# A change to a kernel

A Trainium2 kernel in Tile. Each change is traced through the code before it is run; then its result is given, and at the end why.

## The inputs

From the reference program:

~~~python
D_MODEL = 1024
BATCH = 1
SEQ = 2048
DEPTH = 1
DEC_BATCH = 1
DEC_SEQ = 32
PAST_LEN = 2048
CHUNK = 64
Q_BLOCK = 128
MIX_W = D_MODEL
LRU_W = MIX_W // 2
LRU_HEADS = 8
LRU_BLK = LRU_W // LRU_HEADS
CONV_W = 4
LRU_C = 8.0
MLA_HEADS = 8
QK_NOPE = 64
QK_ROPE = 32
V_DIM = 64
Q_LORA = D_MODEL // 4
KV_LORA = D_MODEL // 8
MLA_W = MLA_HEADS * V_DIM
IN_COLS = 2 * LRU_W + Q_LORA + KV_LORA + QK_ROPE
D_FF = 4 * D_MODEL
ROPE_BASE = 10000.0
EPS = 1e-6
ATTN_SCALE = (QK_NOPE + QK_ROPE) ** -0.5
NEG_INF = -1e30
kernel_name = "hymba_rglru_mla_streaming_step"
_drawn_inputs = setup_inputs
def setup_inputs(seed: int = 0) -> dict:
    key = jax.random.key(seed)
    ks = jax.random.split(key, 32)
    f32 = jnp.float32
    def nrm(k, shape, scale):
        return jax.random.normal(k, shape, f32) * scale
    def gain(k, n):
        return 1.0 + 0.05 * jax.random.normal(k, (DEPTH, n), f32)
    a0 = jax.random.uniform(ks[31], (DEPTH, LRU_W), f32, 0.9, 0.999)
    return {
        "x_prompt": nrm(ks[0], (BATCH, SEQ, D_MODEL), 1.0),
        "x_sample": nrm(ks[1], (DEC_BATCH, DEC_SEQ, D_MODEL), 1.0),
        "cache_ckv": nrm(ks[2], (DEPTH, DEC_BATCH, PAST_LEN, KV_LORA), 1.0),
        "cache_krope": nrm(ks[3], (DEPTH, DEC_BATCH, PAST_LEN, QK_ROPE), 0.5),
        "state_lru_h": nrm(ks[4], (DEPTH, DEC_BATCH, LRU_W), 0.5),
        "state_conv": nrm(ks[5], (DEPTH, DEC_BATCH, CONV_W - 1, LRU_W), 0.5),
        "norm_pre_mix": gain(ks[6], D_MODEL),
        "norm_post_mix": gain(ks[7], D_MODEL),
        "norm_pre_mlp": gain(ks[8], D_MODEL),
        "norm_post_mlp": gain(ks[9], D_MODEL),
        "w_in": nrm(ks[10], (DEPTH, D_MODEL, IN_COLS), D_MODEL ** -0.5),
        "conv_w": nrm(ks[11], (DEPTH, CONV_W, LRU_W), 0.5),
        "conv_b": nrm(ks[12], (DEPTH, LRU_W), 0.02),
        "lru_w_a": nrm(ks[13], (DEPTH, LRU_HEADS, LRU_BLK, LRU_BLK), LRU_BLK ** -0.5),
        "lru_b_a": nrm(ks[14], (DEPTH, LRU_W), 0.02),
        "lru_w_i": nrm(ks[15], (DEPTH, LRU_HEADS, LRU_BLK, LRU_BLK), LRU_BLK ** -0.5),
        "lru_b_i": nrm(ks[16], (DEPTH, LRU_W), 0.02),
        "lru_lambda": jnp.log(a0) - jnp.log1p(-a0),
        "q_norm": gain(ks[17], Q_LORA),
        "w_uq": nrm(ks[18], (DEPTH, Q_LORA, MLA_HEADS, QK_NOPE + QK_ROPE), Q_LORA ** -0.5),
        "kv_norm": gain(ks[19], KV_LORA),
        "w_ukv": nrm(ks[20], (DEPTH, KV_LORA, MLA_HEADS, QK_NOPE + V_DIM), KV_LORA ** -0.5),
        "w_out": nrm(ks[21], (DEPTH, MIX_W, D_MODEL), MIX_W ** -0.5),
        "w_up": nrm(ks[22], (DEPTH, D_MODEL, D_FF), D_MODEL ** -0.5),
        "w_down": nrm(ks[23], (DEPTH, D_FF, D_MODEL), D_FF ** -0.5),
    }
def setup_inputs(seed=0):
    import zlib
    import numpy as np
    out = dict(_drawn_inputs(seed))
    spreads = {}
    factors = {'cache_krope': 2.836, 'lru_b_a': 8.0, 'lru_b_i': 6.486, 'q_norm': 5.787}
    for name, (base, spread) in spreads.items():
        noise = np.random.default_rng([zlib.crc32(name.encode()), seed]).standard_normal(out[name].shape)
        drawn = base * np.exp(spread * noise) if base else spread * noise
        out[name] = __import__('jax').numpy.asarray(drawn.astype(out[name].dtype))
    for name, factor in factors.items():
        out[name] = (out[name] * factor).astype(out[name].dtype)
    return out
~~~

## The kernel

This version passes the check below. Parts that the changes do not touch are left out, as marked.

~~~python
from contextlib import ExitStack
import numpy as np
import concourse.bass as bass
import concourse.tile as tile
from concourse import mybir
F32 = mybir.dt.float32
F32R = mybir.dt.float32r
BF16 = mybir.dt.bfloat16
AF = mybir.ActivationFunctionType
ALU = mybir.AluOpType
AX = mybir.AxisListType
PSUM = bass.MemoryType.PSUM
DRAM = bass.MemoryType.DRAM
D = 1024
KD = 8
LRU = 512
G = 4
NQ = 256
NKV = 128
NR = 32
HEADS = 8
NOPE = 64
FF = 4096
KF = 32
S = 32
EPS = 1e-6
SCALE = float((NOPE + NR) ** -0.5)
NEG = -1e30
TB = 256
# ... lines 30 to 34 left out
    rows = np.concatenate([c, c, -s, s], axis=1).astype(np.float32)
    return np.ascontiguousarray(rows)
def host_layout(**inp):
# ... lines 38 to 64 left out
        axis=1,
# ... lines 66 to 89 left out
    kr = f["cache_krope"][0, 0].T
    a["krope_t"] = np.concatenate([kr, kr], axis=0)
    rows = rope_consts(n, past)
    a["rope_rows"] = rows
# ... lines 94 to 99 stand in the diff
        self.nt = n_prompt // 128
        self.nb = n_prompt // TB
        self.ntok = n_prompt + S
    def pool(self, ctx, name, bufs, space=None):
        kw = {"reuse_waits": "tile"} if space is None else {"space": space}
        if space is PSUM:
            kw["reuse_waits"] = "tile"
        return ctx.enter_context(self.tc.tile_pool(name=name, bufs=bufs, **kw))
    def split(self, hi, lo, src, he, le):
        nc = self.nc
        if he is nc.scalar:
            nc.scalar.activation(out=hi, in_=src, func=AF.Copy)
        elif he is nc.gpsimd:
            nc.gpsimd.tensor_scalar(out=hi, in0=src, scalar1=1.0, scalar2=0.0, op0=ALU.mult, op1=ALU.add)
        else:
            nc.vector.tensor_copy(out=hi, in_=src)
        le.tensor_sub(lo, src, hi.bitcast(F32))
    def mm3(self, out, ah, al, bh, bl, first, last):
        mm = self.nc.tensor.matmul
        mm(out=out, lhsT=ah, rhs=bh, start=first, stop=False)
        mm(out=out, lhsT=ah, rhs=bl, start=False, stop=False)
        mm(out=out, lhsT=al, rhs=bh, start=False, stop=last)
# ... lines 122 to 126 left out
    def consts(self, ctx):
        nc, A = self.nc, self.A
# ... lines 129 to 133 left out
        self.g_pre = c[:, 0:8]
        self.g_mlp = c[:, 8:16]
        self.conv_w = lambda w, g: c[:, 16 + 4 * w + g : 17 + 4 * w + g]
        self.conv_b = c[:, 32:36]
        self.b_a = c[:, 36:40]
        self.b_i = c[:, 40:44]
# ... lines 140 to 145 stand in the diff
        self.ident = p.tile([128, 128], F32, name="ident")
        from concourse.masks import make_identity
        make_identity(nc, self.ident)
        self.rstd = p.tile([128, self.nt + 1], F32, name="rstd")
        self.dram = self.pool(ctx, "dram", 1, DRAM)
        self.ylru_d = self.dram.tile([LRU, self.ntok], F32, name="ylru_d")
        self.o_d = self.dram.tile([LRU, self.ntok], F32, name="o_d")
        self.lat_d = self.dram.tile([self.nt // 4, 128, 4, 512], F32, name="lat_d")
# ... lines 154 to 157 left out
    def front(self):
        nc, A, O = self.nc, self.A, self.O
        C = NQ + NKV + NR
        xpad = TB + S + 4
        with ExitStack() as ctx:
# ... lines 163 to 173 left out
            wa_hi = wp.tile([128, 8, KD, 128], F32R, name="wa_hi")
            wa_lo = wp.tile([128, 8, KD, 128], F32R, name="wa_lo")
            whi = wb.tile([128, KD, C], F32R, name="whi")
            wlo = wb.tile([128, KD, C], F32R, name="wlo")
            wg_hi = wb.tile([128, 2 * G, 128], F32R, name="wg_hi")
            wg_lo = wb.tile([128, 2 * G, 128], F32R, name="wg_lo")
# ... lines 180 to 206 left out
            def stats(b):
                n = size(b)
                rps = pr.tile([128, TB + S], F32, name="rps")
                for t in range((n + 127) // 128):
                    m = min(128, n - t * 128)
                    i = 2 * b + t
                    xr = rp.tile([128, D], F32, name="xrow_t", tag="xr")
                    src = A["x_rows"][i * 128 : i * 128 + 128] if m == 128 else A["xs_rows"]
                    nc.sync.dma_start(out=xr[:m], in_=src)
                    ss = t2.tile([128, 1], F32, name="ss", tag="ss")
                    nc.scalar.activation(out=xr[:m], in_=xr[:m], func=AF.Square, accum_out=ss[:m])
                    self.rsqrt_mean(self.rstd[:m, i : i + 1], ss[:m], D)
                    rb = t2.tile([128, 128], F32, name="rb", tag="rb")
                    nc.vector.tensor_copy(out=rb[:m], in_=self.rstd[:m, i : i + 1].to_broadcast([m, 128]))
                    nc.tensor.matmul(
                        out=rps[:, t * 128 : t * 128 + m], lhsT=rb[:m], rhs=self.ident[:m, :m], start=True, stop=True
                    )
                r = t2.tile([128, TB + S], F32, name="r_all", tag="r_all")
# ... lines 225 to 248 stand in the diff
                    nc.sync.dma_start(out=raw, in_=A["w_b"][:, 2 * q : 2 * q + 2])
                    for k in range(2):
                        kk = 2 * q + k
# ... lines 252 to 258 stand in the diff
                nc.sync.dma_start(out=g_kv, in_=A["g_rows"][:, 3 * D :].to_broadcast([128, NKV]))
            def latents(i, o, xh, xlo, sp_t):
                m = 128 if i < self.nt else S
                rope = t2.tile([128, 2 * NR], F32, name="rope", tag="rope")
                nc.sync.dma_start(out=rope[:m], in_=A["rope_rows"][i * 128 : i * 128 + m])
# ... lines 264 to 314 left out
                rg = tp.tile([128, G, xpad], F32, name="rg", tag="rg")
                ig = tp.tile([128, G, xpad], F32, name="ig", tag="ig")
                for i, (dst, bias) in enumerate(((rg, self.b_a), (ig, self.b_i))):
                    for g in range(G):
                        ps = pg.tile([128, 512], F32, name="psg", tag="psg")
# ... lines 320 to 364 left out
            late = []
# ... lines 366 to 368 left out
            for b in range(self.nb):
                end = b == self.nb - 1
                n = size(b)
                w = TB + (S + 3 if end else 0)
                we = w + (w % 2)
                if b == 0:
# ... lines 375 to 381 stand in the diff
                xl = t2.tile([128, G, 3 + xpad], F32, name="xl", tag="xl")
                if b == 0:
                    nc.vector.memset(xl[:, :, 0:3], 0.0)
                else:
                    nc.vector.tensor_copy(out=xl[:, :, 0:3], in_=xl_prev[:, :, TB : TB + 3])
                if end:
# ... lines 388 to 409 stand in the diff
                            nc.vector.tensor_mul(xl[:, m, TB + 6 : TB + 6 + S], ps[:, TB:n], r_all[:, TB:n])
                        g = m
                        if g == 0:
                            xc = tp.tile([128, G, xpad], F32, name="xc", tag="xc")
# ... lines 414 to 417 left out
                        for k in range(1, 4):
                            nc.vector.scalar_tensor_tensor(
                                out=xc[:, g, :w], in0=xl[:, g, k : k + w], scalar=self.conv_w(k, g),
                                in1=xc[:, g, :w], op0=ALU.mult, op1=ALU.add,
                            )
                    else:
# ... lines 424 to 429 stand in the diff
                if we > w:
                    nc.vector.memset(xc[:, :, w:we], 0.0)
                xch = tp.tile([128, G, xpad], F32R, name="xch", tag="xch")
                xcl = tp.tile([128, G, xpad], F32R, name="xcl", tag="xcl")
                self.split(xch[:, :, :we], xcl[:, :, :we], xc[:, :, :we], nc.gpsimd, nc.vector)
# ... lines 435 to 446 left out
    def alloc_mla(self, ctx):
        n = self.n
        p = self.pool(ctx, "mla", 1)
        self.kv_hi = p.tile([128, n], F32R, name="kv_hi")
        self.kv_lo = p.tile([128, n], F32R, name="kv_lo")
        self.k_hi = [p.tile([128, n], F32R, name=f"k_hi{s}") for s in range(3)]
        self.k_lo = [p.tile([128, n], F32R, name=f"k_lo{s}") for s in range(3)]
        self.cq_hi = p.tile([128, 2, n + S], F32R, name="cq_hi")
        self.cq_lo = p.tile([128, 2, n + S], F32R, name="cq_lo")
    def attn(self):
        nc, A, O = self.nc, self.A, self.O
# ... lines 458 to 472 stand in the diff
            raw = w2.tile([128, HEADS * NOPE], F32, name="uraw", tag="uraw", bufs=1)
            uk_hi = wp.tile([128, HEADS * NOPE], F32R, name="uk_hi")
            uk_lo = wp.tile([128, HEADS * NOPE], F32R, name="uk_lo")
            uv_hi = wp.tile([128, HEADS * NOPE], F32R, name="uv_hi")
            uv_lo = wp.tile([128, HEADS * NOPE], F32R, name="uv_lo")
            nc.sync.dma_start(out=raw, in_=A["w_uk"])
            self.split(uk_hi, uk_lo, raw, nc.gpsimd, nc.vector)
            raw = w2.tile([128, HEADS * NOPE], F32, name="uraw", tag="uraw", bufs=1)
            nc.sync.dma_start(out=raw, in_=A["w_uv"])
            self.split(uv_hi, uv_lo, raw, nc.gpsimd, nc.vector)
            sel = wp.tile([1, 128], BF16, name="sel")
            nc.vector.memset(sel[:, :64], 1.0)
# ... lines 485 to 491 stand in the diff
                nc.vector.memset(h[:, :128].bitcast(F32), 0.0)
                nc.vector.memset(l[:, :128].bitcast(F32), 0.0)
                dgt.append((h, l))
# ... lines 495 to 523 stand in the diff
                nc.sync.dma_start(out=raw, in_=A["w_uq"][h])
# ... lines 525 to 531 stand in the diff
            def gen_q(h, b):
                hi, lo = wq[h]
                t = slice(b, b + QB)
                ps = ps_g.tile([128, QB], F32, name="psq", tag="psg")
                for k in range(2):
                    self.mm3(ps, hi[:, k], lo[:, k], self.cq_hi[:, k, t], self.cq_lo[:, k, t], k == 0, k == 1)
                tab = q1.tile([128, QB], F32, name="tab", tag="tab")
                nc.sync.dma_start(out=tab[64:], in_=A["rope_t"][:, t])
                qf = q1.tile([128, QB], F32, name="qf", tag="qf")
                nc.scalar.activation(out=qf[:64], in_=ps[:64], func=AF.Copy)
# ... lines 542 to 548 stand in the diff
                ps = ps_g.tile([128, QB], F32, name="psq", tag="psg")[:, :S]
                for k in range(2):
                    self.mm3(
                        ps, hi[:, k], lo[:, k], self.cq_hi[:, k, self.n :], self.cq_lo[:, k, self.n :], k == 0, k == 1
                    )
                tab = st.tile([128, S], F32, name="tab_s", tag="tab_s", bufs=1)
# ... lines 555 to 700 stand in the diff
        nkt = self.past // 128
        W = HEADS * S
        with ExitStack() as ctx:
            kp = self.pool(ctx, "sk", 1)
            t2 = self.pool(ctx, "st2", 2)
            pp = self.pool(ctx, "sp", 1)
            ps_s = self.pool(ctx, "ps_s", 2, PSUM)
            ps_t = self.pool(ctx, "ps_t", 2, PSUM)
            ps_o = self.pool(ctx, "ps_o", 1, PSUM)
            ps_g = self.pool(ctx, "ps_g", 1, PSUM)
# ... lines 711 to 757 left out
            for m in range(2):
# ... lines 759 to 763 left out
                for ci, (k0, k1) in enumerate(cuts):
                    np_ = 2 if k1 - k0 > 512 else 1
                    pl = (k1 - k0) // np_
                    ps = ps_s.tile([128, 2, 512], F32, name="pss", tag="pss")
                    for x in range(np_):
                        kc = slice(k0 + x * pl, k0 + x * pl + pl)
                        self.mm3(ps[:, x, :pl], ql_hi[:, mc], ql_lo[:, mc], kt_hi[:, kc], kt_lo[:, kc], True, False)
                        self.mm3(
                            ps[:, x, :pl], qr_hi[64:, mc], qr_lo[64:, mc], kr_hi[64:, kc], kr_lo[64:, kc], False, True
                        )
# ... lines 774 to 784 stand in the diff
                w = t2.tile([128, nch], F32, name="sw", tag="sw")
                f = t2.tile([128, nch], F32, name="sf", tag="sf")
                nc.vector.tensor_reduce(out=mn, in_=nm, axis=AX.X, op=ALU.min)
                nc.scalar.activation(out=e, in_=nm, func=AF.Exp, bias=mn, scale=-1.0)
                nc.vector.tensor_mul(w, e, ls)
# ... lines 790 to 798 left out
            po = ps_o.tile([128, W], F32, name="po", tag="po")
            for u in range(0, nkt + 1, 2):
                kks = [k for k in (u, u + 1) if k <= nkt]
                pt = ps_t.tile([128, 2, 2, 128], F32, name="ptp", tag="ptp")
                hi = t2.tile([128, 2, 256], F32R, name="pt_hi", tag="pt_hi")
                lo = t2.tile([128, 2, 256], F32R, name="pt_lo", tag="pt_lo")
# ... lines 805 to 820 left out
            pv = ps_g.tile([64, HEADS, S], F32, name="pv", tag="pq")
# ... lines 822 to 829 left out
        nc, A = self.nc, self.A
# ... lines 831 to 859 left out
                ps = pp.tile([128, 2, 512], F32, name="ps", tag="ps")
# ... lines 861 to 867 left out
                xr = tp.tile([128, D], F32, name="xr", tag="xr")
# ... lines 869 to 885 left out
    def mlp(self):
        nc, A, O = self.nc, self.A, self.O
# ... lines 888 to 892 left out
        TM = max(b - a for a, b in blocks)
        GF = 2
        with ExitStack() as ctx:
# ... lines 896 to 912 left out
            for a, b in blocks:
                T = b - a
# ... lines 915 to 922 left out
                    xr = rp.tile([128, D], F32, name="xr", tag="xr")
# ... lines 924 to 979 left out
                for i, m in tiles:
                    xr = rp.tile([128, D], F32, name="xr", tag="xr")
# ... lines 982 to 994 left out
                    nc.gpsimd.tensor_tensor(out=yo[:m], in0=yo[:m], in1=xr[:m], op=ALU.add)
                    nc.gpsimd.dma_start(out=O["y"][a + i : a + i + m], in_=yo[:m])
NEEDCTX = ("alloc_mla",)
E = mybir.EngineType
PE = E.PE
# ... lines 1000 to 1011 stand in the diff
Step.main_front = main_front
Step.main = main
def kernel(**inputs):
# ... lines 1015 to 1020 left out
    A = {k: nc.dram_tensor(k, v.shape, mybir.dt.from_np(v.dtype), kind="ExternalInput").ap() for k, v in arrays.items()}
# ... lines 1022 to 1024 left out
    O = {k: nc.dram_tensor(k, s, F32, kind="ExternalOutput").ap() for k, s in outs.items()}
# ... lines 1026 to 1038 left out
~~~

## The check

Each version is built for the chip and then run in the instruction-level simulator with its race detector on. The run must end, and the outputs must be finite and agree with the reference within bounds. A version can fail by a data race, a semaphore race, a deadlock, NaN or inf, wrong values, a read of memory that it has not written, or a refusal by the build. The simulator fills memory that was never written with NaN and refuses most reads of bytes that still belong to an earlier tile. Tile gives a tile its slot at its first write; tiles of one tag take their slots in the order in which the code first writes them, while other ready work may be reordered; a deadlock over slots is found when the kernel is built. The race detector takes semaphore waits and drains, with what follows from them, as order. Queue order serves between TensorE's matmuls and transposes, except in the row-tile case below; on another engine it does not order a compute instruction's write after an earlier compute instruction's read, whatever the distance. It also counts as data races, when nothing orders them, two engines on one PSUM bank and 32-partition quadrant, reads included; two matmuls from different row tiles of one tiling mode into one bank and quadrant; and two Pool instructions in which different Q7 cores both read or both write the same 16 partitions, the cores being counted from each operand's start partition. A wait on an engine's compute instruction covers its earlier compute instructions. Most reads of SBUF or PSUM bytes last written under another tensor's name are refused, padding included.

## Change 1, to the kernel above

~~~diff
--- before.py
+++ after.py
@@ -94,6 +94,8 @@
     a["rope_t"] = rows.T
     return {k: np.ascontiguousarray(v) for k, v in a.items()}
 class Step:
+    LEAD = 6000
+    AHEAD = 1
     def __init__(self, nc, tc, A, O, n_prompt, past):
         self.nc, self.tc, self.A, self.O = nc, tc, A, O
         self.n, self.past = n_prompt, past
@@ -140,6 +142,8 @@
         self.lam = c[:, 44:48]
         self.h0 = c[:, 48:52]
         self.g_q = c[:, 52:54]
+        self.g_qs = p.tile([128, 2], F32, name="g_qs")
+        nc.vector.tensor_scalar(out=self.g_qs, in0=self.g_q, scalar1=SCALE, scalar2=None, op0=ALU.mult)
         self.conv0 = c[:, 54:66].rearrange("p (g w) -> p g w", g=G)
         self.neg_half = p.tile([128, 1], F32, name="neg_half")
         nc.vector.memset(self.neg_half, -0.5)
@@ -225,24 +229,15 @@
                 nc.scalar.activation(out=r[:, :n], in_=rps[:, :n], func=AF.Copy)
                 return r
             def load_wa(m):
-                tags = ("rg", "xch") if m % 2 else ("ig", "xcl")
-                raw = tp.tile([128, KD, 128], F32, name="wa_raw_t", tag=tags[0])
+                raw = tp.tile([128, KD, 128], F32, name="wa_raw_t", tag=("ig", "rg", "xcl", "xch")[m % 4])
                 nc.sync.dma_start(out=raw, in_=A["w_a"][m])
-                if m < 2:
-                    for k in range(KD):
-                        g = self.g_pre[:, k : k + 1]
-                        nc.scalar.activation(out=wa_hi[:, m, k], in_=raw[:, k], func=AF.Copy, scale=g)
-                        nc.vector.scalar_tensor_tensor(
-                            out=wa_lo[:, m, k], in0=raw[:, k], scalar=g, in1=wa_hi[:, m, k].bitcast(F32),
-                            op0=ALU.mult, op1=ALU.subtract,
-                        )
-                    return
-                sc = tp.tile([128, KD, 128], F32, name="wa_sc", tag=tags[1])
-                nc.gpsimd.tensor_tensor(
-                    out=sc, in0=raw, in1=self.g_pre[:, :, None].to_broadcast([128, KD, 128]), op=ALU.mult
-                )
-                nc.scalar.activation(out=wa_hi[:, m], in_=sc, func=AF.Copy)
-                nc.vector.tensor_sub(wa_lo[:, m], sc, wa_hi[:, m].bitcast(F32))
+                for k in range(KD):
+                    g = self.g_pre[:, k : k + 1]
+                    nc.scalar.activation(out=wa_hi[:, m, k], in_=raw[:, k], func=AF.Copy, scale=g)
+                    nc.vector.scalar_tensor_tensor(
+                        out=wa_lo[:, m, k], in0=raw[:, k], scalar=g, in1=wa_hi[:, m, k].bitcast(F32),
+                        op0=ALU.mult, op1=ALU.subtract,
+                    )
             def load_wb():
                 for q in range(4):
                     raw = tp.tile([128, 2, C], F32, name="wraw", tag="rg" if q % 2 else "ig")
@@ -252,7 +247,7 @@
                         nc.scalar.activation(
                             out=whi[:, kk], in_=raw[:, k], func=AF.Copy, scale=self.g_pre[:, kk : kk + 1]
                         )
-                        nc.vector.scalar_tensor_tensor(
+                        nc.gpsimd.scalar_tensor_tensor(
                             out=wlo[:, kk], in0=raw[:, k], scalar=self.g_pre[:, kk : kk + 1],
                             in1=whi[:, kk].bitcast(F32), op0=ALU.mult, op1=ALU.subtract,
                         )
@@ -375,7 +370,7 @@
                     load_wa(0)
                     xh, xlo = load_x(0, 4)
                     load_wa(1)
-                    r_all = stats(0)
+                    r_all = None
                 else:
                     xh, xlo = nxt
                     r_all = r_next
@@ -388,22 +383,9 @@
                     nc.vector.tensor_copy(out=xl[:, :, TB + 3 : TB + 6], in_=self.conv0)
                 gt = None
                 xc = None
-                for m in range(8):
-                    if b == 0 and m >= 2:
-                        load_wa(m)
-                    if b == 0 and m == 7:
-                        load_wb()
-                        wg_raw = rp.tile([128, 2 * G, 128], F32, name="wg_raw", tag="xr")
-                        nc.sync.dma_start(out=wg_raw, in_=A["w_gate"].rearrange("p a g c -> p (a g) c"))
-                        self.split(wg_hi, wg_lo, wg_raw, nc.scalar, nc.vector)
-                    ps = pp.tile([128, 512], F32, name="ps", tag="ps")
-                    for k in range(KD):
-                        self.mm3(
-                            ps[:, :n], wa_hi[:, m, k], wa_lo[:, m, k], xh[:, k, :n], xlo[:, k, :n],
-                            k == 0, k == KD - 1,
-                        )
-                    if late and m == 0:
-                        late.pop(0)()
+                held = []
+                def evac(m, ps):
+                    nonlocal xc, gt
                     if m < 4:
                         nc.vector.tensor_mul(xl[:, m, 3 : 3 + TB], ps[:, :TB], r_all[:, :TB])
                         if end:
@@ -424,6 +406,29 @@
                         if m == 4:
                             gt = tp.tile([128, G, xpad], F32, name="gt", tag="gt")
                         nc.vector.tensor_mul(gt[:, m - 4, :n], ps[:, :n], r_all[:, :n])
+                for m in range(8):
+                    if b == 0 and m >= 2:
+                        load_wa(m)
+                    if b == 0 and m == 7:
+                        load_wb()
+                        wg_raw = rp.tile([128, 2 * G, 128], F32, name="wg_raw", tag="xr")
+                        nc.sync.dma_start(out=wg_raw, in_=A["w_gate"].rearrange("p a g c -> p (a g) c"))
+                        self.split(wg_hi, wg_lo, wg_raw, nc.scalar, nc.vector)
+                    ps = pp.tile([128, 512], F32, name="ps", tag="ps")
+                    for k in range(KD):
+                        self.mm3(
+                            ps[:, :n], wa_hi[:, m, k], wa_lo[:, m, k], xh[:, k, :n], xlo[:, k, :n],
+                            k == 0, k == KD - 1,
+                        )
+                    if late and m == 0:
+                        late.pop(0)()
+                    held.append((m, ps))
+                    if r_all is None and m == 2:
+                        r_all = stats(0)
+                    if r_all is not None:
+                        for x in held:
+                            evac(*x)
+                        held.clear()
                 xl_prev = xl
                 if not end:
                     nxt = load_x(b + 1)
@@ -458,15 +463,15 @@
         with ExitStack() as ctx:
             wp = self.pool(ctx, "aw", 1)
             w2 = self.pool(ctx, "aw2", 2)
-            vp = self.pool(ctx, "v", self.nt)
+            vp = self.pool(ctx, "v", 1)
             qp = self.pool(ctx, "q", 2)
             q1 = self.pool(ctx, "q1", 1)
-            pp = self.pool(ctx, "p", 6)
+            pp = self.pool(ctx, "p", 12)
             ptp = self.pool(ctx, "pt", 2)
             dg = self.pool(ctx, "dg", 1)
             st = self.pool(ctx, "st", 6)
             op = self.pool(ctx, "o", 2)
-            ps_s = self.pool(ctx, "ps_s", 2, PSUM)
+            ps_s = self.pool(ctx, "ps_s", 4, PSUM)
             ps_t = self.pool(ctx, "ps_t", 2, PSUM)
             ps_o = self.pool(ctx, "ps_o", 1, PSUM)
             ps_g = self.pool(ctx, "ps_g", 1, PSUM)
@@ -485,7 +490,7 @@
             nc.vector.memset(sel[:, 64:], 0.0)
             neg = wp.tile([1, 64], BF16, name="neg")
             nc.vector.memset(neg, NEG)
-            NDG = 1
+            NDG = 2
             dgt = []
             for d in range(NDG):
                 h, l = dg.tile([128, 512], F32R, name=f"dg_hi{d}"), dg.tile([128, 512], F32R, name=f"dg_lo{d}")
@@ -495,29 +500,27 @@
             QB = 512
             ndg = [0]
             v = {}
-            def gen_k(p):
-                for b in range(0, self.n, 512):
-                    t = slice(b, b + 512)
-                    ps = ps_g.tile([128, 512], F32, name="psg", tag="psg")
-                    c = slice(128 * p, 128 * p + 128)
-                    self.mm3(ps, uk_hi[:, c], uk_lo[:, c], self.kv_hi[:, t], self.kv_lo[:, t], True, True)
-                    for e in range(2):
-                        s = (2 * p + e) % 3
-                        r = slice(64 * e, 64 * e + 64)
-                        nc.scalar.activation(out=self.k_hi[s][:64, t], in_=ps[r], func=AF.Copy)
-                        nc.vector.tensor_sub(self.k_lo[s][:64, t], ps[r], self.k_hi[s][:64, t].bitcast(F32))
-            def gen_v(g):
-                for i in range(self.nt):
-                    ps = ps_g.tile([128, 4, 64], F32, name="psv", tag="psg")
-                    t, c = slice(128 * i, 128 * i + 128), slice(256 * g, 256 * g + 256)
-                    self.mm3(
-                        ps.rearrange("p h v -> p (h v)"), self.kv_hi[:, t], self.kv_lo[:, t], uv_hi[:, c], uv_lo[:, c],
-                        True, True,
-                    )
-                    vt = vp.tile([128, 4, 2, 64], F32R, name="vt", tag="vt")
-                    nc.scalar.activation(out=vt[:, :, 0], in_=ps, func=AF.Copy)
-                    nc.vector.tensor_sub(vt[:, :, 1], ps, vt[:, :, 0].bitcast(F32))
-                    v[i] = vt
+            def gen_k(p, b):
+                t = slice(512 * b, 512 * b + 512)
+                ps = ps_g.tile([128, 512], F32, name="psg", tag="psg")
+                c = slice(128 * p, 128 * p + 128)
+                self.mm3(ps, uk_hi[:, c], uk_lo[:, c], self.kv_hi[:, t], self.kv_lo[:, t], True, True)
+                for e in range(2):
+                    s = (2 * p + e) % 3
+                    r = slice(64 * e, 64 * e + 64)
+                    nc.scalar.activation(out=self.k_hi[s][:64, t], in_=ps[r], func=AF.Copy)
+                    nc.vector.tensor_sub(self.k_lo[s][:64, t], ps[r], self.k_hi[s][:64, t].bitcast(F32))
+            def gen_v(g, i):
+                ps = ps_g.tile([128, 4, 64], F32, name="psv", tag="psg")
+                t, c = slice(128 * i, 128 * i + 128), slice(256 * g, 256 * g + 256)
+                self.mm3(
+                    ps.rearrange("p h v -> p (h v)"), self.kv_hi[:, t], self.kv_lo[:, t], uv_hi[:, c], uv_lo[:, c],
+                    True, True,
+                )
+                vt = vp.tile([128, 4, 2, 64], F32R, name=f"vt{i}", tag=f"vt{i}")
+                nc.scalar.activation(out=vt[:, :, 0], in_=ps, func=AF.Copy)
+                nc.vector.tensor_sub(vt[:, :, 1], ps, vt[:, :, 0].bitcast(F32))
+                v[g, i] = vt
             wq = {}
             def load_wq(h):
                 raw = w2.tile([128, 2, 128], F32, name="qraw", tag="qraw", bufs=1)
@@ -525,7 +528,7 @@
                 hi = w2.tile([128, 2, 128], F32R, name="uq_hi", tag="uq_hi")
                 lo = w2.tile([128, 2, 128], F32R, name="uq_lo", tag="uq_lo")
                 nc.gpsimd.tensor_tensor(
-                    out=raw, in0=raw, in1=self.g_q[:, :, None].to_broadcast([128, 2, 128]), op=ALU.mult
+                    out=raw, in0=raw, in1=self.g_qs[:, :, None].to_broadcast([128, 2, 128]), op=ALU.mult
                 )
                 self.split(hi, lo, raw, nc.gpsimd, nc.vector)
                 wq[h] = hi, lo
@@ -542,7 +545,7 @@
                 nc.vector.tensor_mul(qf[64:], ps[64:], tab[64:])
                 qh = qp.tile([128, QB], F32R, name="qh", tag="qh")
                 ql = qp.tile([128, QB], F32R, name="ql", tag="ql")
-                self.split(qh, ql, qf, nc.gpsimd, nc.vector)
+                self.split(qh, ql, qf, nc.gpsimd, nc.gpsimd)
                 return qh, ql
             def gen_q_sample(h):
                 hi, lo = wq[h]
@@ -555,146 +558,226 @@
                 nc.sync.dma_start(out=tab[64:], in_=A["rope_t"][:, self.n :])
                 nc.scalar.activation(out=self.qs[:64, h], in_=ps[:64], func=AF.Copy)
                 nc.vector.tensor_mul(self.qs[64:, h], ps[64:], tab[64:])
-            def scores(h, j, q):
+            def score_items(h, j):
                 s = h % 3
-                qh, ql = q
-                out = []
-                for t in range(2):
+                rows = [[], []]
+                items = []
+                def row(t):
                     i = 2 * j + t
-                    nk = 128 * (i + 1)
-                    cuts = [(0, nk)] if nk <= 1024 else [(0, 128 * ((i + 2) // 2)), (128 * ((i + 2) // 2), nk)]
-                    nch = len(cuts)
-                    qc = slice((128 * i) % QB, (128 * i) % QB + 128)
-                    mx = st.tile([128, 2], F32, name="mx", tag="mx")
-                    nm = st.tile([128, 2], F32, name="nm", tag="nm")
-                    ls = st.tile([128, 2], F32, name="ls", tag="ls")
-                    ch = []
-                    for ci, (k0, k1) in enumerate(cuts):
-                        ln = k1 - k0
-                        np_ = 1 if ln <= 512 else 2
-                        pl = ln // np_
-                        nmm = max(pl, 256)
-                        ps = ps_s.tile([128, 2, 512], F32, name="pss", tag="pss")
-                        for x in range(np_):
-                            kc = slice(k0 + x * pl, k0 + x * pl + nmm)
-                            last = k1 == nk and x == np_ - 1
+                    nparts = -(-(i + 1) // 4)
+                    cuts, k0 = [], 0
+                    for x in range(nparts):
+                        k1 = k0 + 128 * ((i + 1 + nparts - 1 - x) // nparts)
+                        cuts.append((k0, k1))
+                        k0 = k1
+                    S_ = {}
+                    def part(c, k0, k1):
+                        def go():
+                            if c == 0:
+                                S_["nm"] = st.tile([128, 4], F32, name="nm", tag="nm")
+                                S_["ls"] = st.tile([128, 4], F32, name="ls", tag="ls")
+                            nm, ls = S_["nm"], S_["ls"]
+                            qc = slice((128 * i) % QB, (128 * i) % QB + 128)
+                            qh, ql = qcur[h, j // 2]
+                            ln = k1 - k0
+                            n = max(ln, 256)
+                            kc = slice(k0, k0 + n)
+                            last = c == nparts - 1
+                            ps = ps_s.tile([128, 512], F32, name="pss", tag="pss")
                             self.mm3(
-                                ps[:, x, :nmm], qh[:, qc], ql[:, qc], self.k_hi[s][:, kc], self.k_lo[s][:, kc],
+                                ps[:, :n], qh[:, qc], ql[:, qc], self.k_hi[s][:, kc], self.k_lo[s][:, kc],
                                 True, not last,
                             )
                             if last:
                                 nc.tensor.matmul(
-                                    out=ps[:, x, pl - 64 : pl], lhsT=sel, rhs=neg, start=False, stop=True
+                                    out=ps[:, ln - 64 : ln], lhsT=sel, rhs=neg, start=False, stop=True
                                 )
-                        src = ps[:, :np_, :pl]
-                        nc.vector.reduce_max(mx[:, ci : ci + 1], src, axis=AX.XY)
-                        nc.vector.tensor_scalar(
-                            out=nm[:, ci : ci + 1], in0=mx[:, ci : ci + 1], scalar1=-SCALE, scalar2=None, op0=ALU.mult
-                        )
-                        p = pp.tile([128, 1024], F32, name="p", tag="p")
-                        nc.scalar.activation(
-                            out=p[:, :ln].rearrange("p (a b) -> p a b", a=np_), in_=src, func=AF.Exp,
-                            bias=nm[:, ci : ci + 1], scale=SCALE, accum_out=ls[:, ci : ci + 1],
-                        )
-                        ch.append((p, k0, k1))
-                    f = st.tile([128, 2], F32, name="f", tag="f")
-                    if nch == 1:
-                        nc.vector.reciprocal(out=f[:, :1], in_=ls[:, :1])
-                    else:
-                        m = st.tile([128, 1], F32, name="m", tag="m")
-                        e = st.tile([128, 2], F32, name="e", tag="e")
-                        w = st.tile([128, 2], F32, name="w", tag="w")
-                        nc.vector.tensor_tensor(out=m, in0=nm[:, 0:1], in1=nm[:, 1:2], op=ALU.min)
-                        nc.scalar.activation(out=e, in_=nm, func=AF.Exp, bias=m, scale=-1.0)
-                        nc.vector.tensor_mul(w, e, ls)
-                        nc.vector.tensor_tensor(out=m, in0=w[:, 0:1], in1=w[:, 1:2], op=ALU.add)
-                        nc.vector.reciprocal(out=m, in_=m)
-                        nc.vector.tensor_scalar(out=f, in0=e, scalar1=m, scalar2=None, op0=ALU.mult)
-                    for ci, (p, k0, k1) in enumerate(ch):
-                        nc.gpsimd.tensor_scalar(
-                            out=p[:, : k1 - k0], in0=p[:, : k1 - k0], scalar1=f[:, ci : ci + 1], scalar2=0.0,
-                            op0=ALU.mult, op1=ALU.add,
-                        )
-                    out.append(ch)
-                return out
-            def weighted(h, j, rows):
+                            c1 = slice(c, c + 1)
+                            nc.vector.tensor_reduce(
+                                out=nm[:, c1], in_=ps[:, :ln], axis=AX.X, op=ALU.max, negate=True
+                            )
+                            p = pp.tile([128, 512], F32, name="p", tag="p")
+                            nc.scalar.activation(
+                                out=p[:, :ln], in_=ps[:, :ln], func=AF.Exp, bias=nm[:, c1], scale=1.0,
+                                accum_out=ls[:, c1],
+                            )
+                            rows[t].append((p, k0, k1))
+                            if last:
+                                finish(nm, ls)
+                        return go
+                    def finish(nm, ls):
+                        r = st.tile([128, 1], F32, name="r", tag="r")
+                        e = None
+                        if nparts == 1:
+                            nc.vector.reciprocal(out=r, in_=ls[:, :1])
+                        else:
+                            m = st.tile([128, 1], F32, name="m", tag="m")
+                            e = st.tile([128, 4], F32, name="e", tag="e")
+                            w = st.tile([128, 4], F32, name="w", tag="w")
+                            c = slice(0, nparts)
+                            nc.vector.tensor_reduce(out=m, in_=nm[:, c], axis=AX.X, op=ALU.min)
+                            nc.scalar.activation(out=e[:, c], in_=nm[:, c], func=AF.Exp, bias=m, scale=-1.0)
+                            nc.vector.tensor_mul(w[:, c], e[:, c], ls[:, c])
+                            nc.vector.reduce_sum(r, w[:, c], axis=AX.X)
+                            nc.vector.reciprocal(out=r, in_=r)
+                        for x, (p, k0, k1) in enumerate(rows[t]):
+                            nc.gpsimd.tensor_scalar(
+                                out=p[:, : k1 - k0], in0=p[:, : k1 - k0], scalar1=r,
+                                scalar2=0.0 if e is None else e[:, x : x + 1],
+                                op0=ALU.mult, op1=ALU.add if e is None else ALU.mult,
+                            )
+                    for c, (k0, k1) in enumerate(cuts):
+                        items.append((3 * max(k1 - k0, 256) / 2.4, part(c, k0, k1)))
+                row(0)
+                row(1)
+                return items, rows
+            def weighted_steps(h, j, rows):
                 def blk(t, kk):
                     for p, k0, k1 in rows[t]:
                         if k0 <= 128 * kk < k1:
                             return p[:, 128 * kk - k0 : 128 * kk - k0 + 128]
-                po = ps_o.tile([128, 256], F32, name="po", tag="po")
-                for u in range(j + 1):
-                    pt = ps_t.tile([128, 512], F32, name="ptp", tag="ptp")
-                    if u < j:
-                        order = [(2 * u, 0), (2 * u, 1), (2 * u + 1, 0), (2 * u + 1, 1)]
-                        kks = (2 * u, 2 * u + 1)
-                        c0 = 0
-                        hi = ptp.tile([128, 512], F32R, name="pt_hi", tag="pt_hi")
-                        lo = ptp.tile([128, 512], F32R, name="pt_lo", tag="pt_lo")
-                    else:
-                        order = [None, (2 * u + 1, 1), (2 * u, 0), (2 * u, 1)]
-                        kks = (2 * u + 1, 2 * u)
-                        c0 = 128
-                        hi, lo = dgt[ndg[0] % NDG]
-                        ndg[0] += 1
-                    for x, o in enumerate(order):
-                        if o is not None:
-                            nc.tensor.transpose(
-                                out=pt[:, 128 * x : 128 * x + 128], in_=blk(o[1], o[0]), identity=self.ident
+                S_ = {}
+                def step(u):
+                    def tr():
+                        pt = ps_t.tile([128, 512], F32, name="ptp", tag="ptp")
+                        if u < j:
+                            order = [(2 * u, 0), (2 * u, 1), (2 * u + 1, 0), (2 * u + 1, 1)]
+                            c0 = 0
+                            hi = ptp.tile([128, 512], F32R, name="pt_hi", tag="pt_hi")
+                            lo = ptp.tile([128, 512], F32R, name="pt_lo", tag="pt_lo")
+                        else:
+                            order = [None, (2 * u + 1, 1), (2 * u, 0), (2 * u, 1)]
+                            c0 = 128
+                            hi, lo = dgt[ndg[0] % NDG]
+                            ndg[0] += 1
+                        for x, o in enumerate(order):
+                            if o is not None:
+                                nc.tensor.transpose(
+                                    out=pt[:, 128 * x : 128 * x + 128], in_=blk(o[1], o[0]), identity=self.ident
+                                )
+                        nc.scalar.activation(out=hi[:, c0:], in_=pt[:, c0:], func=AF.Copy)
+                        nc.vector.tensor_sub(lo[:, c0:], pt[:, c0:], hi[:, c0:].bitcast(F32))
+                        S_[u] = hi, lo
+                    def pv():
+                        if u == 0:
+                            S_["po"] = ps_o.tile([128, 256], F32, name="po", tag="po")
+                        po = S_["po"]
+                        hi, lo = S_.pop(u)
+                        kks = (2 * u, 2 * u + 1) if u < j else (2 * u + 1, 2 * u)
+                        for x, kk in enumerate(kks):
+                            vv = v[h // 4, kk][:, h % 4].rearrange("p a b -> p (a b)")
+                            for y, part in enumerate((hi, lo)):
+                                nc.tensor.matmul(
+                                    out=po, lhsT=vv, rhs=part[:, 256 * x : 256 * x + 256],
+                                    start=(u == 0 and x + y == 0), stop=(u == j and x + y == 2),
+                                )
+                        if u == j:
+                            ot = op.tile([64, 256], F32, name="ot", tag="ot")
+                            os_ = op.tile([64, 256], F32, name="os", tag="os")
+                            nc.scalar.activation(out=ot, in_=po[64:], func=AF.Copy)
+                            nc.vector.tensor_add(os_, po[:64], ot)
+                            nc.sync.dma_start(
+                                out=self.o_d[64 * h : 64 * h + 64, 256 * j : 256 * j + 256], in_=os_
                             )
-                    nc.scalar.activation(out=hi[:, c0:], in_=pt[:, c0:], func=AF.Copy)
-                    nc.vector.tensor_sub(lo[:, c0:], pt[:, c0:], hi[:, c0:].bitcast(F32))
-                    for x, kk in enumerate(kks):
-                        vv = v[kk][:, h % 4].rearrange("p a b -> p (a b)")
-                        for y, part in enumerate((hi, lo)):
-                            nc.tensor.matmul(
-                                out=po, lhsT=vv, rhs=part[:, 256 * x : 256 * x + 256], start=(u == 0 and x + y == 0),
-                                stop=(u == j and x + y == 2),
-                            )
-                ot = op.tile([64, 256], F32, name="ot", tag="ot")
-                os_ = op.tile([64, 256], F32, name="os", tag="os")
-                nc.scalar.activation(out=ot, in_=po[64:], func=AF.Copy)
-                nc.vector.tensor_add(os_, po[:64], ot)
-                nc.sync.dma_start(out=self.o_d[64 * h : 64 * h + 64, 256 * j : 256 * j + 256], in_=os_)
+                        if h == 3 and u in v_after.get(j, ()):
+                            for i in (2 * u, 2 * u + 1):
+                                gen_v(1, i)
+                    return tr, pv
+                return [step(u) for u in range(j + 1)]
             def load_lat(b):
                 t = slice(512 * b, 512 * b + 512)
-                raw = pp.tile([128, 2, 512], F32, name="lraw", tag="p")
-                nc.sync.dma_start(out=raw, in_=self.lat_d[b, :, 2:])
-                self.split(self.kv_hi[:, t], self.kv_lo[:, t], raw[:, 0], nc.gpsimd, nc.vector)
+                def get(x):
+                    raw = pp.tile([128, 512], F32, name="lraw", tag="p")
+                    nc.sync.dma_start(out=raw, in_=self.lat_d[b, :, x])
+                    return raw
+                self.split(self.kv_hi[:, t], self.kv_lo[:, t], get(2), nc.gpsimd, nc.vector)
+                raw = get(3)
                 for s in range(3):
                     self.split(
-                        self.k_hi[s][64:, t], self.k_lo[s][64:, t], raw[64:, 1],
+                        self.k_hi[s][64:, t], self.k_lo[s][64:, t], raw[64:],
                         (nc.scalar, nc.gpsimd, nc.gpsimd)[s], (nc.vector, nc.gpsimd, nc.gpsimd)[s],
                     )
-                raw = pp.tile([128, 2, 512], F32, name="lraw", tag="p")
-                nc.sync.dma_start(out=raw, in_=self.lat_d[b, :, :2])
-                self.split(self.cq_hi[:, :, t], self.cq_lo[:, :, t], raw, nc.scalar, nc.vector)
-            pend = None
+                for x in range(2):
+                    self.split(self.cq_hi[:, x, t], self.cq_lo[:, x, t], get(x), nc.scalar, nc.vector)
+            NJ = self.nt // 2
+            qcur = {}
+            qseen = {(0, 0)}
+            def put_q(h, b):
+                qcur[h, b] = gen_q(h, 512 * b)
             load_wq(0)
             for b in range(self.n // 512):
                 load_lat(b)
             t = slice(self.n, self.ntok)
             self.split(self.cq_hi[:, :, t], self.cq_lo[:, :, t], self.lat_s[:, :2], nc.gpsimd, nc.vector)
-            gen_k(0)
-            gen_v(0)
-            q = None
-            for h in range(HEADS):
-                for j in range(self.nt // 2):
-                    if j % 2 == 0:
-                        q = gen_q(h, 256 * j)
-                    if j == 1:
-                        gen_q_sample(h)
-                        if h + 1 < HEADS:
-                            load_wq(h + 1)
-                    if j == max(1, self.nt // 4) and h % 2 == 1 and h + 1 < HEADS:
-                        gen_k((h + 1) // 2)
-                    cur = (h, j, scores(h, j, q))
-                    if pend:
-                        weighted(*pend)
-                        if pend[0] == 3 and pend[1] == self.nt // 2 - 1:
-                            gen_v(1)
-                    pend = cur
-            weighted(*pend)
+            mix = [x for p in zip(range(NJ - 1, -1, -1), range(NJ)) for x in p][:NJ]
+            orders = [list(range(NJ))] + [mix] * (HEADS - 1)
+            groups = [(h, j) for h in range(HEADS) for j in orders[h]]
+            v_after = {}
+            for u in range(NJ):
+                v_after.setdefault([j for j in orders[3] if j >= u][-1], []).append(u)
+            sc, steps = [], []
+            for gi, (h, j) in enumerate(groups):
+                it, rows = score_items(h, j)
+                sc.append(it)
+                steps.append((h, j, rows))
+            def extra(gi):
+                h, j = groups[gi]
+                out = []
+                if gi + 1 < len(groups):
+                    h2, j2 = groups[gi + 1]
+                    if (h2, j2 // 2) not in qseen:
+                        qseen.add((h2, j2 // 2))
+                        out.append((1300, lambda: put_q(h2, j2 // 2)))
+                if j == 0:
+                    out.append((700, lambda: gen_q_sample(h)))
+                    if h + 1 < HEADS:
+                        out.append((0, lambda: load_wq(h + 1)))
+                if h % 2 == 1 and h + 1 < HEADS and j in kslots:
+                    for b in kslots[j]:
+                        out.append((650, lambda b=b: gen_k((h + 1) // 2, b)))
+                return out
+            nkb = self.n // 512
+            kslots = {}
+            for b in range(nkb):
+                kslots.setdefault(min(NJ - 1, 1 + b * NJ // (nkb + 1)), []).append(b)
+            for b in range(nkb):
+                gen_k(0, b)
+                if b == 0:
+                    put_q(0, 0)
+                    gen_v(0, 0)
+                    gen_v(0, 1)
+            for i in range(2, self.nt):
+                gen_v(0, i)
+            STEP = 880
+            events = [(-1e9, n, x[1]) for n, x in enumerate(sc[0])]
+            t0 = 0
+            tr, pv = [], []
+            for gi, (h, j, rows) in enumerate(steps):
+                its = (extra(gi + 1) + sc[gi + 1]) if gi + 1 < len(groups) else []
+                span = STEP * (j + 1) + sum(c for c, _ in its)
+                acc = 0
+                tot = sum(c for c, _ in its) or 1
+                for c, e in its:
+                    events.append((t0 + span * acc / tot - self.LEAD, len(events), e))
+                    acc += c
+                for u, (f, g) in enumerate(weighted_steps(h, j, rows)):
+                    tr.append(f)
+                    pv.append(g)
+                    p = len(pv) - 1
+                    events.append((t0 + span * u / (j + 1), len(events), p))
+                t0 += span
+            events.sort(key=lambda e: e[:2])
+            for e in extra(0):
+                e[1]()
+            n_tr = 0
+            for _, _, e in events:
+                if callable(e):
+                    e()
+                    continue
+                while n_tr < min(len(pv), e + 1 + self.AHEAD):
+                    tr[n_tr]()
+                    n_tr += 1
+                pv[e]()
     def attn_sample(self):
         nc, A = self.nc, self.A
         nk = self.past + S
@@ -774,11 +857,11 @@
                     src = ps[:, :np_, :pl]
                     nc.vector.reduce_max(mx[:, ci : ci + 1], src, axis=AX.XY)
                     nc.vector.tensor_scalar(
-                        out=nm[:, ci : ci + 1], in0=mx[:, ci : ci + 1], scalar1=-SCALE, scalar2=None, op0=ALU.mult
+                        out=nm[:, ci : ci + 1], in0=mx[:, ci : ci + 1], scalar1=-1.0, scalar2=None, op0=ALU.mult
                     )
                     nc.scalar.activation(
                         out=p[:, k0:k1].rearrange("p (a b) -> p a b", a=np_), in_=src, func=AF.Exp,
-                        bias=nm[:, ci : ci + 1], scale=SCALE, accum_out=ls[:, ci : ci + 1],
+                        bias=nm[:, ci : ci + 1], scale=1.0, accum_out=ls[:, ci : ci + 1],
                     )
                 mn = t2.tile([128, 1], F32, name="smn", tag="smn")
                 e = t2.tile([128, nch], F32, name="se", tag="se")
@@ -1000,12 +1083,19 @@
 def main(self):
     with self.tc.manual_schedule(engines={PE}):
         self.front()
-    with ExitStack() as ctx:
-        self.alloc_mla(ctx)
-        self.attn()
+        with ExitStack() as ctx:
+            self.alloc_mla(ctx)
+            self.attn()
     self.attn_sample()
     self.wout()
     self.mlp()
+def main_attn(self):
+    with self.tc.manual_schedule(engines={PE}):
+        self.front()
+        with ExitStack() as ctx:
+            self.alloc_mla(ctx)
+            self.attn()
+Step.main_attn = main_attn
 def main_front(self):
     with self.tc.manual_schedule(engines={PE}):
         self.front()
~~~

### Trace

1. Hunks, in order.
 - `LEAD = 6000`, `AHEAD = 1`: class constants.
 - `g_qs`: new [128,2] constant, `g_q` times SCALE.
 - `load_wa`: one raw tile, tag by `m % 4`; split per k on ACT and DVE for every m.
 - `load_wb`: the `wlo` instruction moves to Pool.
 - `r_all = None` for block 0; `evac` and `held`; `stats(0)` comes after m == 2.
 - attn pools: v 16 bufs to 1, p 6 to 12, ps_s 2 to 4; NDG 2.
 - `gen_k(p, b)`, `gen_v(g, i)` with tags `vt{i}`; `load_wq` uses `g_qs`; the `gen_q` split is all Pool.
 - scores and weighted become item and step closures sorted by time; `load_lat` uses [128,512] tiles.
 - sample softmax loses SCALE; attn enters the PE manual schedule; `main_attn` is added.

2. `g_qs`: `tensor_scalar(out=self.g_qs, in0=self.g_q, ...)` fills both columns before `load_wq` reads it. Both `gen_q` and `gen_q_sample` take `wq[h]`, so SCALE enters the 64 plain rows and the rope rows alike. The prompt exp has `scale=1.0` with bias nm = -max, and the sample path has -1.0 and 1.0. SCALE is applied exactly once.

3. `load_wa`: raw is 8*128 = 1024 floats; the tags' own tiles hold 4*(256+32+4) = 1168, so slots do not grow. m = 4 returns to "ig" after m = 0's split, whose readers need no PE work. `load_wb` then uses ig and rg. Nothing waits backwards here.

4. `nc.gpsimd.scalar_tensor_tensor`: in0, scalar, in1 and out are all SBUF, so Pool's ban on PSUM is not touched. All operands start at partition 0. The Trainium skill does not say that Pool lacks this operation; some doubt remains.

5. Front hold: can PE block on itself? For b = 0, m = 0, 1, 2 each write a "ps" tile, and none is evacuated until `stats(0)`, whose matmul into `rps` follows m = 2 in PE's fixed order. So pool `pp` needs three slots. Its line is among those left out (163 to 173). The hold ends exactly at the third tile and asks no more; with three slots, `stats` runs in its own pool and `evac` frees all three before m = 3. `nonlocal xc, gt` is legal, since both are bound in `front`; `g` is local to `evac`. From b = 1 on `r_all` is set and each tile leaves at once. This stays the residual risk of this hunk.

6. PSUM in attn: ps_s 4 x [128,512] F32 = 4 banks, ps_t 2, ps_o 1, ps_g 1. Total 8 of 8.

7. SBUF, in bytes. mla: kv 16384, k 49152, cq 33280 = 98816. attn: uk/uv 8192, uraw 2048, qraw 1024, uq 4096, v 16*2048 = 32768, q 8192, q1 4096, p 12*2048 = 24576, pt 8192, dg 8192, o 4096 = 105472. Sum 204288. Small items (ident 512, the constants and rstd, st tags, sel, neg, qs 1024, sample latents) come to about 4500. That is about 208800 against about 208 KiB. Unprinted constants can be no more than about 4 KB; the growth from NDG is 4096.

8. Event order: does any step run before its items? `mix` for NJ = 8 is 7,0,6,1,5,2,4,3; head 0 goes 0..7. Items for the next group lie at t0 + span*acc/tot - 6000. With AHEAD 1, its first transpose stands at the current group's last step, span/(j+1) before the group ends. Current j = 0, next 6: items cost 2080 + 2240 = 4320, span 880 + 4320 = 5200, under 6000. Current j = 1, next 5: 3680 + 1300 + 650, span 7390, half is 3695. Longer groups leave less. The last item always precedes the transpose, so `blk` finds filled, normalised rows.

9. p slots: can PE order deadlock? Tiles per group: j 0 and 1 have 2, 2 and 3 have 4, 4 and 5 have 6, 6 and 7 have 8. Before a group's first transpose all earlier groups' transposes are emitted, and the group needs at most 8 of 12 slots. For the backpressure through four ps_s banks, item m needs enough earlier p tiles released on PE.
 - Sequence 7,0,6: group 7 spans 7040 + 1340 = 8380. Group 6's items run from T+2380 to about T+7002. Group 7's parts 0 to 3 of both rows are released at T, T+2095, T+4190, T+6285. Even without the backpressure enough slots are free: 8+2+8 = 18 in all, with at least four already free at the first item.
 - Sequence 4,3,next 7: 6+4+8 = 18; the first item of 7 is at about t0-3969, when group 4 (start t0-8100, 1620 per step) has issued transposes up to u = 3.
 - Head 0 opens with 2,2,4; the lraw tiles before it are freed without PE.
 Room remains at each point.

10. Transposes against pv: transpose n stands after pv n-2 and before pv n-1; pt, pt_hi and pt_lo have two slots each. Diagonal buffers alternate over two pairs, and a reuse is at least two groups later in transposes, after its pv. Their first 128 columns are zeroed for each `d`, and `c0 = 128` never overwrites them. `po` has one slot, and pv order is serial.

11. q slots, two. Head 0: q1 is made before j = 1's scores, q2 before j = 3's into q0's slot, whose last reader j = 1 is issued. Mixed heads request blocks 3,0,2,1: block 2 is made before group 1's scores, after group 6 last read block 3; block 1 before group 5's, after group 1 last read block 0; the next head's 3 before group 3's, after group 4. `load_wq(h+1)` comes at j = 0, before those, and after all of head h-1's q work.

12. k: `kslots` gives j 1, 2, 4, 5 for b 0..3. In odd h it writes slots (h+1)%3 and (h+2)%3, while h reads h%3; head h-1's scores are all issued. All four blocks precede head h+1.

13. v: `v_after` gives u 0..3 to j = 3, and 4, 5, 6, 7 to themselves. In order 7,0,6,1,5,2,4,3 each is the last use of blocks 2u, 2u+1, and `gen_v(1, i)` follows that pv, so the single `vt{i}` slot is freed by earlier PE work. Head 4 reads `v[1, kk]` afterwards.

14. Softmax: cuts for 15 blocks are 4,4,4,3 and for 13 are 4,3,3,3; they cover the row. Row 0 has ln 128, n 256, and reads keys already made by `gen_k(0, 0)`; only :ln is reduced. nm holds -max, min gives -global max, e = exp(max_c - max), and p is scaled by r*e. Unwritten nm columns are never read, as c is sliced. The mask takes the last 64 columns of the last part. `scalar1` is F32 [128,1], and so is `scalar2` in rows with more than one part.

15. Bank conflicts: ACT's exp follows DVE's reduce through nm, DVE's `lo` follows ACT's `hi`, and `os_` follows `ot`; each is a data dependency that Tile turns into a wait.

16. `load_lat`: index 2 feeds kv, 3 the rope rows from partition 64, 0 and 1 cq, matching the old slices.

17. Weighing: no certain fault appears. The riskiest new access is the p-slot reuse under fixed PE order, closed by `while n_tr < min(len(pv), e + 1 + self.AHEAD)` together with the 6000 lead. The unseen slot count of `pp` could give a deadlock at build; next come a Pool operand refusal and space. The forecast is a pass.

Verdict before the run: it passes the check (chance of passing: 75 in 100).

### Result

The version was refused by the build.

~~~text
ValueError: I-515: Engine Pool is invalid for TensorScalarPtr instruction. Must be DVE. A scalar_tensor_tensor runs only on the Vector engine (DVE), and the compiler refuses the program. Use nc.vector.scalar_tensor_tensor
  line 1120, in kernel: main(st)
  line 1085, in main: self.front()
  line 413, in front: load_wb()
  line 250, in load_wb: nc.gpsimd.scalar_tensor_tensor(
~~~

## Why change 1 failed

Another version passed the same check. Against the failing version (the hunks that bear on the fault; 8 others are left out):

~~~diff
--- before.py
+++ after.py
@@ -247,7 +250,7 @@
                         nc.scalar.activation(
                             out=whi[:, kk], in_=raw[:, k], func=AF.Copy, scale=self.g_pre[:, kk : kk + 1]
                         )
-                        nc.gpsimd.scalar_tensor_tensor(
+                        nc.vector.scalar_tensor_tensor(
                             out=wlo[:, kk], in0=raw[:, k], scalar=self.g_pre[:, kk : kk + 1],
                             in1=whi[:, kk].bitcast(F32), op0=ALU.mult, op1=ALU.subtract,
                         )
~~~

The fault is the one-word engine change in `load_wb`, where `nc.vector.scalar_tensor_tensor(` became `nc.gpsimd.scalar_tensor_tensor(` for `wlo[:, kk]`. The call multiplies `raw[:, k]` by the per-partition operand `self.g_pre[:, kk : kk + 1]` and subtracts `whi[:, kk].bitcast(F32)`. The builder turns it into a TensorScalarPtr instruction, and the message gives the deciding rule: that instruction "Must be DVE". The rule comes from the message.

The refusal comes while `main` runs `self.front()`. In block 0, at `m == 7`, `load_wb()` is called, and its first pass (q = 0, kk = 0) issues the call. Nothing in `attn` has been reached, so pool sizes, event order and slots played no part. Operand memory does not matter either: all of it is SBUF.

In the kernel before the change the same instruction stood on `nc.vector`, which is what protected it. The passing version restores `nc.vector.scalar_tensor_tensor(` and leaves the operands alone. That line alone removes this refusal, and it cures it: the same arithmetic runs on an engine that has the instruction. The other edits are not needed for this message.

On a chip. The build refuses this version, so no program exists and nothing reaches a chip.

The trace in hindsight. Step 4 went wrong. It reached the very call and closed it with "in0, scalar, in1 and out are all SBUF, so Pool's ban on PSUM is not touched". That tests operand memory, not whether the engine has the instruction. "Some doubt remains" was recorded, yet step 17 ranked "a Pool operand refusal" behind a possible deadlock and forecast a pass.

The printed code gave a warning: every other `scalar_tensor_tensor` shown is on `nc.vector`, while the printed Pool arithmetic uses `tensor_scalar`, `tensor_tensor` and, through `split`, `tensor_sub`. The Trainium skill, on the Vector engine, also names `scalar_tensor_tensor` among the operations whose SBUF inputs are compared. Neither proves the ban.

The run does not settle the other doubts: the build stopped at this call, and 8 hunks of the passing version are left out. Step 7's printed sum of 204288 bytes recounts.

To carry over. When a change moves an instruction to another engine, check first that the engine has that instruction at all; legal operand memory does not show it. `scalar_tensor_tensor` with a per-partition scalar must stay on `nc.vector`.
